# Convolution and state-space mixer layer followed by a mixture of experts

A Trainium2 kernel in raw Bass, and a series of changes to it. Each change is traced through the code, then its result is given.

Each engine runs its own program in one block, and named semaphores order the engines. PE fills eight PSUM banks with the jobs listed in `JOBS`. `take` waits until the earlier job in the same bank has been read, `filled` counts finished jobs, and `act_read` and `dve_read` count the reads. Weights stream through the six-slot `ring`. The depthwise convolution that fills `vv` has 31 taps: DVE's `conv` handles the 256 prompt columns two chunks at a time, while Pool (chunks 0 to 5) and DVE's `conv_seqs` (chunks 6 and 7) handle the 64 sample columns. `conv` also produces the prompt columns of `xc` with 4 taps, before the `mean` matmuls, the state-space part and the experts follow.

## The inputs

The reference program's inputs, by name, type and shape:

~~~text
x_prompt: float32 [1, 256, 1024]
x_sample: float32 [8, 8, 1024]
state_conf_conv: float32 [1, 8, 30, 1024]
state_ssm_conv: float32 [1, 8, 3, 1536]
state_ssm: float32 [1, 8, 16, 64, 128]
ln_mix: float32 [1, 1024]
w_in: float32 [1, 1024, 4624]
conf_dw_w: float32 [1, 31, 1024]
conf_dw_b: float32 [1, 1024]
conf_ln_g: float32 [1, 1024]
conf_ln_b: float32 [1, 1024]
ssm_conv_w: float32 [1, 4, 1536]
ssm_conv_b: float32 [1, 1536]
ssm_dt_bias: float32 [1, 16]
ssm_a_log: float32 [1, 16]
ssm_d: float32 [1, 16]
ssm_norm_g: float32 [1, 1024]
w_out: float32 [1, 2048, 1024]
ln_ffn: float32 [1, 1024]
router_group_w: float32 [1, 1024, 4]
router_group_b: float32 [1, 4]
router_expert_w: float32 [1, 4, 1024, 8]
router_expert_b: float32 [1, 4, 8]
expert_w_gate: float32 [1, 32, 1024, 512]
expert_w_up: float32 [1, 32, 1024, 512]
expert_w_down: float32 [1, 32, 512, 1024]
ln_final: float32 [1024]
~~~

## The kernel

This version passes the check below. Parts that the changes do not touch are left out, as marked.

~~~python
from contextlib import ExitStack
import concourse.bass as bass
from concourse import mybir
ALU = mybir.AluOpType
ACT = mybir.ActivationFunctionType
AX = mybir.AxisListType
F32 = mybir.dt.float32
I32 = mybir.dt.int32
P = 128
D = 1024
KD = D // P
TP = 256
NB, TB = 8, 8
TS = NB * TB
T = TP + TS
TILES = [(0, 128), (128, 128), (256, 64)]
NC = D // P
KW = 31
HIST = KW - 1
SW = 4
SH = SW - 1
H, HD, NS, G = 16, 64, 128, 2
XBC = D + 2 * G * NS
XC_N = XBC // P
C_UA, C_UB, C_Z, C_X, C_DT = 0, D, 2 * D, 3 * D, 3 * D + XBC
SEQ_W = HIST + TB
U_W = HIST + TP + NB * SEQ_W
XSEQ_W = SH + TB
X_W = SH + TP + NB * XSEQ_W
EPS = 1e-6
NE, EG, NG = 32, 8, 4
FE = 512
CAP = 64
MAXPASS = T // CAP
NC_POOL = 6
BIG = 8192.0
R = 6
UNIT = 4096
UNITS = ["ub0", "ua0", "ub1", "ua1", "x0", "x1", "x2", "z0", "z1", "o0", "o1", "o2", "o3"]
N_MIX = len(UNITS)
R_DWB, R_LNG, R_LNB, R_NG, N_PAR = KW, KW + 1, KW + 2, KW + 3, KW + 4
def bank_jobs():
    jobs = [(("xt", r, q), "dve") for r in range(3) for q in range(2)]
    for c in range(NC):
        jobs += [(("in", "b", c), "act")]
        if c == 0:
            jobs += [(("par",), "act"), (("spar",), "act")]
            jobs += [(("cst", h, q), "act") for h in range(2) for q in range(2)]
        jobs += [(("in", "a", c), "act")]
    jobs += [(("in", "dt", 0), "act")]
    for c in range(XC_N):
        jobs += [(("in", "x", c), "act")]
        if c == 0:
            jobs += [(("dtT",), "act")]
        if c == 1:
            jobs += [(("ut", q), "act") for q in range(2)] + [(("us", q), "act") for q in range(2)]
    for c in range(NC):
        jobs += [(("in", "z", c), "act")]
        if c == 1:
            jobs += [(("xtail", q), "act") for q in range(3)] + [(("xs", q), "act") for q in range(3)]
    jobs += [(("mean",), "dve")]
    for r in range(3):
        jobs += [(("xT", r, q), "dve") for q in range(2)] + [(("bT", r), "dve")]
        jobs += [(("acum", r), "dve"), (("cb", r), "dve")]
        jobs += [(("seg", r, q), "dve") for q in range(4)]
        if r == 0:
            jobs += [(("var",), "act")]
        if r > 0:
            jobs += [(("eb", r, q), "act") for q in range(2 if r < 2 else 1)]
        if r == 1:
            jobs += [(("hpT", q), "act") for q in range(2)]
        if r == 1:
            jobs += [(("yo", q), "dve") for q in range(2)]
        if r < 2:
            jobs += [((kind, r, q), "act" if r == 0 else "dve") for kind in ("yd", "st") for q in range(2)]
    jobs += [(("yds",), "dve")]
    jobs += [(("h0T", 0, q), "act") for q in range(2)]
    for c in range(NC):
        if c + 1 < NC:
            jobs += [(("h0T", c + 1, q), "act") for q in range(2)]
        jobs += [(("sts", c, q), "dve") for q in range(2)]
        jobs += [(("yos", c), "dve")]
    jobs += [(("rms",), "act")]
    jobs += [(("rms1",), "act")]
    jobs += [(("out", r, q), "dve") for r in range(2) for q in range(2)] + [(("outs",), "dve")]
    jobs += [(("h2", r, q), "dve") for r in range(3) for q in range(2)]
    jobs += [(("lg",), "dve"), (("rank",), "dve"), (("slots",), "dve")]
    return jobs
JOBS = bank_jobs()
J = {name: n for n, (name, _) in enumerate(JOBS)}
RANK = {}
for _who in ("act", "dve"):
    for _i, _n in enumerate([n for n, (_, who) in enumerate(JOBS) if who == _who]):
        RANK[_n] = _i
def build(nc, A, O):
    hn_dram = nc.dram_tensor("hn_scratch", (T, D), F32).ap()
    ye_dram = nc.dram_tensor("ye_scratch", (T * 4, D // 2), F32).ap()
    with ExitStack() as ctx:
        def sb(name, shape, dt=F32):
            return ctx.enter_context(nc.sbuf_tensor(name, shape, dt))
        sems = {}
        def S(name):
            if name not in sems:
                sems[name] = ctx.enter_context(nc.semaphore("s_" + name))
            return sems[name]
        bank = [ctx.enter_context(nc.psum_tensor(f"bank{i}", [P, 512], F32)) for i in range(8)]
        ring = sb("ring", [P, R, UNIT])
        xt = sb("xt", [P, 3, D])
        xtf = xt[:, :, :].rearrange("p r d -> p (r d)")
        ra = sb("region_a", [P, NC * U_W + KD * T])
        rb = sb("region_b", [P, XC_N * X_W])
        zz = sb("zz", [P, NC, T])
        vv = sb("vv", [P, NC, T])
        xc = sb("xc", [P, XC_N, T])
        yt = sb("yt", [P, NC, T])
        flat = lambda t: t[:, :, :].rearrange("p c t -> p (c t)")
        zf, vf, xcf, yf = flat(zz), flat(vv), flat(xc), flat(yt)
        ident = sb("ident", [P, P])
        tri = sb("tri", [P, P])
# ... lines 120 to 186 left out
        def moe(n):
            at[0] += n
            assert at[0] <= NC * U_W + KD * T
            return ra[:, at[0] - n:at[0]]
# ... lines 191 to 207 left out
        sel0 = r3(moe(3 * CAP))
        wait_word = moe(6)
        M_SSUM, M_G1, M_M1, M_M2, M_E, M_R, M_W1, M_W2, M_S1, M_S2, M_T = range(11)
        def toks(r):
            return slice(TILES[r][0], TILES[r][0] + TILES[r][1])
        def bc(ap, shape):
            return ap.to_broadcast(shape)
        def wait(eng, sem, value):
            if isinstance(value, int) and value <= 0:
                return
            eng.wait_ge(sem, value)
        def wait_apart(eng, sem, value):
            eng.wait_ge(S("ident"), 1)
            eng.wait_ge(sem, value)
        filled = S("filled")
        free = {"act": S("act_read"), "dve": S("dve_read")}
        def take(pe, *name):
            n = J[name]
            if n >= 8:
                pe.wait_ge(free[JOBS[n - 8][1]], RANK[n - 8] + 1)
            return bank[n % 8]
        def got(eng, *name):
            eng.wait_ge(filled, J[name] + 1)
            return bank[J[name] % 8]
        def read_of(name):
            n = J[name]
            return free[JOBS[n][1]], RANK[n] + 1
        def after_read(eng, *name):
            eng.wait_ge(*read_of(name))
        ring_in = [S(f"ring_in{s}") for s in range(R)]
        def landed(eng, unit):
            n = UNITS.index(unit)
            eng.wait_ge(ring_in[n % R], 16 * (n // R + 1))
            return ring[:, n % R, :]
        slot_pre = [len([n for n in range(N_MIX) if n % R == s]) for s in range(R)]
        u_slot = [(N_MIX + m) % R for m in range(R)]
        ctx.enter_context(nc.allow_non_contiguous_dma(reason="small parameters and state rows"))
        block = ctx.enter_context(nc.Block())
        w_in = A["w_in"][0].rearrange("(p k) c -> p k c", k=KD)
        w_out = A["w_out"][0].rearrange("(c p) n -> p c n", p=P)
        def expert_src(m, e):
            w = [A["expert_w_gate"], A["expert_w_up"], A["expert_w_down"]][m % 3]
            v = w[0, bass.ds(e, 1)].rearrange("e a b -> (e a) b")
            return v.rearrange("(p k) f -> p (k f)", p=P)
        @block.sync
        def _(sp_):
            def load_x(r, sem):
                t0, n = TILES[r]
                src = A["x_prompt"][0, t0:t0 + n, :] if r < 2 else A["x_sample"].rearrange("b t d -> (b t) d")
                sp_.dma_start(xt[0:n, r, :], src).then_inc(sem, 16)
            for r in range(3):
                load_x(r, S(f"x_in{r}"))
            sp_.dma_start(lnmix[:, :], A["ln_mix"].rearrange("a (p k) -> (a p) k", k=KD)).then_inc(S("mix_in"), 16)
            last = {"ub0": ("in", "a", 3), "ua0": ("in", "a", 3), "ub1": ("in", "a", 7), "ua1": ("in", "a", 7),
                    "x0": ("in", "x", 3), "x1": ("in", "x", 7), "x2": ("in", "x", 11),
                    "z0": ("in", "z", 3), "z1": ("in", "z", 7)}
            col = {"ub": C_UB, "ua": C_UA, "x": C_X, "z": C_Z}
            def slot_free(n):
                if n >= R:
                    old = UNITS[n - R]
                    if old == "o3":
                        sp_.wait_ge(filled, J[("outs",)] + 1)
                    elif old[0] == "o":
                        sp_.wait_ge(S("wo_used"), int(old[1]) + 1)
                    else:
                        sp_.wait_ge(filled, J[last[old]] + 1)
            for n, unit in enumerate(UNITS):
                slot_free(n)
# ... lines 276 to 278 left out
                else:
                    c0 = col[kind] + 512 * i
                    dst, src = ring[:, n % R, :].rearrange("p (k c) -> p k c", k=KD), w_in[:, :, c0:c0 + 512]
                sp_.dma_start(dst, src).then_inc(ring_in[n % R], 16)
                if n == 1:
                    ld = lambda dst, src: sp_.dma_start(dst, src).then_inc(S("par_in"), 16)
                    ld(pst[0:KW, :], A["conf_dw_w"][0])
                    for row, name in ((R_DWB, "conf_dw_b"), (R_LNG, "conf_ln_g"), (R_LNB, "conf_ln_b"),
# ... lines 287 to 293 left out
            def first_expert_unit(m):
                slot_free(N_MIX + m)
                sp_.dma_start(ring[:, u_slot[m], :], expert_src(m, m // 3)).then_inc(ring_in[u_slot[m]], 16)
# ... lines 297 to 319 left out
            def expert_unit(i, m):
                b = m // 3
                sp_.wait_ge(S("gu_done") if m % 3 < 2 else S("dn_done"), 2 * i + b - 1)
                sp_.dma_start(ring[:, u_slot[m], :], expert_src(m, 2 * i + b)).then_inc(ring_in[u_slot[m]], 16)
            with sp_.Fori(1, NE // 2 - 1) as i:
# ... lines 325 to 342 left out
            for r, (t0, n) in enumerate(TILES):
                sp_.wait_ge(S("y_final"), r + 1)
                dst = O["y_prompt"][0, t0:t0 + n, :] if r < 2 else O["y_sample"].rearrange("b t d -> (b t) d")
                sp_.dma_start(dst, xt[0:n, r, :]).then_inc(S("y_out"), 16)
            sp_.wait_ge(S("y_out"), 48)
            sp_.wait_ge(S("hp_out"), 16)
        @block.gpsimd
        def _(pool):
            own = [0]
            def link(ins):
                own[0] += 1
                ins.then_inc(S("pool_own"), 1)
                pool.wait_ge(S("pool_own"), own[0])
# ... lines 356 to 363 left out
            link(pool.memset(xb[:, :, 0:SH], 0.0))
            sel = lambda o, pat, op, fill, base, cm: pool.affine_select(
                out=o, in_=o, compare_op=op, fill=fill, base=base, pattern=pat, channel_multiplier=cm)
            sel(ident[:, :], [[-1, P]], ALU.not_equal, 1.0, 0, 1).then_inc(S("ident"), 1)
            sel(tri[:, :], [[1, P]], ALU.is_ge, 0.0, 0, -1)
            sel(later[:, :], [[1, P]], ALU.is_ge, 1.0, 0, -1)
            sel(before[:, :], [[-1, P]], ALU.is_ge, 1.0, 0, 1)
            sel(trib[:, :], [[1, TS]], ALU.is_ge, 0.0, 0, -1)
            link(sel(laterb[:, :], [[-1, TS]], ALU.is_gt, 0.0, 0, 1))
            for m in (trib, laterb):
                v = m[:, :].rearrange("p (b i) -> p b i", b=NB)
                link(sel(v, [[-TB, NB], [0, TB]], ALU.is_ge, 0.0, 0, 1))
                link(sel(v, [[TB, NB], [0, TB]], ALU.is_ge, 0.0, TB - 1, -1))
            link(sel(bmask[:, :], [[-TB, NB]], ALU.is_ge, 0.0, 0, 1))
            link(sel(bmask[:, :], [[TB, NB]], ALU.is_ge, 0.0, TB - 1, -1))
            pool.memset(dtk[:, :, :], 0.0).then_inc(S("consts"), 1)
            for c in range(NC):
                b = c % 2
                after_read(pool, "in", "a", c)
                pool.tensor_tensor(u[:, c, HIST:HIST + TP], uac[b][:, 0:TP], sig[b][:, 0:TP], ALU.mult)
                link(pool.tensor_tensor(usc[:, c, :], uac[b][:, TP:T], sig[b][:, TP:T], ALU.mult))
                pool.tensor_copy(u_seq[:, c, :, HIST:], usc[:, c, :].rearrange("p (b t) -> p b t", b=NB))\
                    .then_inc(S("glu"), 1)
            pool.wait_ge(S("glu"), NC)
            pool.wait_ge(*read_of(("cst", 1, 1)))
            w4 = lambda w, k, n: bc(w[:, 0:n, k:k + 1].unsqueeze(3), [P, n, NB, TB])
            acc = vv[:, 0:NC_POOL, TP:T].rearrange("p c (b t) -> p c b t", b=NB)
            tmp4 = tmp[:, 0:NC_POOL * TS].rearrange("p (c b t) -> p c b t", c=NC_POOL, b=NB)
            pool.wait_ge(filled, J[("us", 1)] + 1)
            link(pool.tensor_tensor(acc, u_seq[:, 0:NC_POOL, :, 0:TB], w4(par, 0, NC_POOL), ALU.mult))
            link(pool.tensor_tensor(acc, acc, w4(par, R_DWB, NC_POOL), ALU.add))
            for k in range(1, KW):
                link(pool.tensor_tensor(tmp4, u_seq[:, 0:NC_POOL, :, k:k + TB], w4(par, k, NC_POOL), ALU.mult))
                ins = pool.tensor_tensor(acc, acc, tmp4, ALU.add)
                if k < KW - 1:
                    link(ins)
                else:
                    ins.then_inc(S("conv_s"), 1)
            pool.wait_ge(S("conv_s"), 1)
            after_read(pool, "in", "x", XC_N - 1)
            link(pool.tensor_copy(xb_seq[:, :, :, SH:], xs[:, :, :].rearrange("p c (b t) -> p c b t", b=NB)))
            acc = xc[:, :, TP:T].rearrange("p c (b t) -> p c b t", b=NB)
            tmp4 = tmp.rearrange("p (c b t) -> p c b t", c=XC_N, b=NB)
            pool.wait_ge(S("u_out"), 16 * (1 + NB))
            link(pool.tensor_tensor(acc, xb_seq[:, :, :, 0:TB], w4(spar, 0, XC_N), ALU.mult))
            link(pool.tensor_tensor(acc, acc, w4(spar, SW, XC_N), ALU.add))
            for k in range(1, SW):
                link(pool.tensor_tensor(tmp4, xb_seq[:, :, :, k:k + TB], w4(spar, k, XC_N), ALU.mult))
                ins = pool.tensor_tensor(acc, acc, tmp4, ALU.add)
                if k < SW - 1:
                    link(ins)
                else:
                    ins.then_inc(S("xconv_s"), 1)
            pool.wait_ge(S("xconv_s"), 1)
            pool.wait_ge(S("x_out"), 16 * (1 + SH))
            for r, (t0, n) in enumerate(TILES):
                sg = seg if r < 2 else segs
                pool.wait_ge(S("dte"), r + 1)
                after_read(pool, "xT", r, 1)
# ... lines 423 to 459 left out
            def carry_wait(w):
                pool.tensor_tensor(wait_word[:, w:w + 1], halfrow, halfrow, ALU.add)
            def gather_dma(b):
                pool.indirect_dma_start(gat[b], None, hn_dram[:, :],
                                        bass.IndirectOffsetOnAxis(ap=gcur[b][0:CAP, 0:1], axis=0),
                                        bounds_check=T - 1, oob_is_err=False).then_inc(S(f"gath{b}"), 16)
            def scatter_dma(b, sem):
                pool.indirect_dma_start(ye_dram[:, :], bass.IndirectOffsetOnAxis(ap=scur[b][:, 0:1], axis=0),
                                        yo[b], None, bounds_check=4 * T - 1, oob_is_err=False)\
                    .then_inc(sem, 16)
            pool.tensor_copy(gcur[1], gidx[:, 1:2]).then_inc(S("cur"), 1)
            pool.wait_ge(S("cur"), 1)
            gather_dma(1)
            def expert(i, b):
                e = 2 * i + b
                pool.wait_ge(S("xg_T"), e + 1)
                pool.tensor_copy(gcur[b], gidx[:, bass.ds(e + 2, 1)])
                wait(pool, S(f"scat{b}"), 16 * i)
                pool.tensor_copy(scur[b], sidx[:, bass.ds(e, 1)]).then_inc(S("cur"), 1)
                pool.wait_ge(S("cur"), e + 2)
                carry_wait(0)
                gather_dma(b)
                pool.wait_ge(S("yo"), e + 1)
                carry_wait(1)
                scatter_dma(b, S(f"scat{b}"))
# ... lines 485 to 516 left out
        def _(pe):
# ... lines 518 to 526 left out
            def project(name, unit, c):
                pt = take(pe, *name)
                if unit is None:
                    w, m = wdt, H
                else:
                    w, m = landed(pe, unit).rearrange("p (k c) -> p k c", k=KD)[:, :, P * c:P * c + P], P
                for k in range(KD):
                    ins = pe.matmul(pt[0:m, 0:T], w[:, k, :], ht[:, k, :], start=k == 0, stop=k == KD - 1)
                ins.then_inc(filled, 1)
# ... lines 536 to 562 left out
            for c in range(XC_N):
# ... lines 564 to 570 left out
                if c == 1:
                    pe.wait_ge(S("glu"), NC)
                    for q in range(2):
                        pt = take(pe, "ut", q)
                        for k in range(4):
                            ins = pe.transpose(pt[0:HIST, P * k:P * k + P], u[:, 4 * q + k, TP:TP + HIST],
                                               ident[:, :])
                        ins.then_inc(filled, 1)
                    for q in range(2):
                        pt = take(pe, "us", q)
                        for k in range(4):
                            ins = pe.transpose(pt[0:TS, P * k:P * k + P], usc[:, 4 * q + k, :], ident[:, :])
                        ins.then_inc(filled, 1)
            for c in range(NC):
                project(("in", "z", c), f"z{c // 4}", c % 4)
                if c == 1:
                    after_read(pe, "in", "x", XC_N - 1)
                    for q in range(3):
                        pt = take(pe, "xtail", q)
                        for k in range(4):
                            ins = pe.transpose(pt[0:SH, P * k:P * k + P], xb[:, 4 * q + k, TP:TP + SH], ident[:, :])
                        ins.then_inc(filled, 1)
                    for q in range(3):
                        pt = take(pe, "xs", q)
                        for k in range(4):
                            ins = pe.transpose(pt[0:TS, P * k:P * k + P], xs[:, 4 * q + k, :], ident[:, :])
                        ins.then_inc(filled, 1)
            pe.wait_ge(S("conv"), NC)
            pe.wait_ge(S("conv_s"), 1)
            pe.wait_ge(S("conv_s2"), 1)
            pt = take(pe, "mean")
            for c in range(NC):
                ins = pe.matmul(pt[:, 0:T], ones[:, :], vv[:, c, :], start=c == 0, stop=c == NC - 1)
            ins.then_inc(filled, 1)
            pe.wait_ge(S("xact"), 1)
            for r, (t0, n) in enumerate(TILES):
                m_tri, m_later = (tri, later) if r < 2 else (trib, laterb)
                tt = toks(r)
                for q in range(2):
                    pt = take(pe, "xT", r, q)
                    for k in range(4):
                        ins = pe.transpose(pt[0:n, P * k:P * k + P], xc[:, 4 * q + k, tt], ident[:, :])
                    ins.then_inc(filled, 1)
                pt = take(pe, "bT", r)
                for g in range(G):
                    ins = pe.transpose(pt[0:n, P * g:P * g + P], xc[:, NC + g, tt], ident[:, :])
                ins.then_inc(filled, 1)
                pe.wait_ge(S("dta"), 1)
# ... lines 619 to 693 left out
            def states_T(c):
                pe.wait_ge(S(f"h0_in{c}"), 16)
                for q in range(2):
                    pt = take(pe, "h0T", c, q)
                    for k in range(4):
                        ins = pe.transpose(pt[:, P * k:P * k + P], h0[c][:, 4 * q + k, :], ident[:, :])
                    ins.then_inc(filled, 1)
# ... lines 701 to 719 left out
            def out_rows(c, r, q):
                w = landed(pe, f"o{c // 4}").rearrange("p (c n) -> p c n", c=4)[:, c % 4, 512 * q:512 * q + 512]
                mix = vv[:, c, toks(r)] if c < NC else yt[:, c - NC, toks(r)]
                dst = ob[2 * r + q][:, :] if r < 2 else ob[4][64 * q:64 * q + 64, :]
                return pe.matmul(dst, mix, w, start=c == 0, stop=c == 2 * NC - 1)
            def gated_norm():
                pe.wait_ge(S("ysq"), 1)
                for g, name in enumerate(("rms", "rms1")):
                    pt = take(pe, name)
                    for k in range(4):
                        ins = pe.matmul(pt[:, 0:T], ones[:, :], sq[:, 4 * g + k, :], start=k == 0, stop=k == 3)
                    ins.then_inc(filled, 1)
# ... lines 732 to 772 left out
            def slot_values(pt):
                for n_, (r, w) in enumerate([(r, w) for r in range(3) for w in range(2)]):
                    n = TILES[r][1]
                    ins = pe.matmul(pt[:, 0:3 * NE], osel[0:n, r, w, :],
                                    val[w][0:n, r, :, :].rearrange("p c e -> p (c e)"), start=n_ == 0, stop=n_ == 5)
                return ins
            pe.wait_ge(S("osel"), 1)
            slot_values(take(pe, "slots")).then_inc(filled, 1)
            after_read(pe, "slots")
            pe.wait_ge(free["act"], len([1 for _, who in JOBS if who == "act"]))
            def tokens_T(b):
                for k in range(KD):
                    ins = pe.transpose(bank[2 + b][:, CAP * k:CAP * k + CAP], gat[b][:, k:D:KD], ident[0:CAP, 0:CAP])
                return ins
            def carry_wait(b):
                pe.transpose(bank[2 + b][:, 0:P], ident[:, :], ident[:, :])
            def gate_up(b, wg, wu):
                for k in range(KD):
                    st = dict(start=k == 0, stop=k == KD - 1)
                    pe.matmul(bank[b][0:CAP, :], xgt[b][:, k, :], wg[:, FE * k:FE * k + FE], **st)
                    ins = pe.matmul(bank[b][CAP:P, :], xgt[b][:, k, :], wu[:, FE * k:FE * k + FE], **st)
                return ins
            def hidden_T(b):
                for k in range(4):
                    ins = pe.transpose(bank[4 + b][:, CAP * k:CAP * k + CAP], hid[b][:, k:FE:4], ident[0:CAP, 0:CAP])
                return ins
            def down(b, wd):
                for k in range(4):
                    for q in range(2):
                        ins = pe.matmul(bank[6 + b][CAP * q:CAP * q + CAP, :], hidt[b][:, k, :],
                                        wd[:, D * k + 512 * q:D * k + 512 * q + 512], start=k == 0, stop=k == 3)
                return ins
# ... lines 805 to 812 left out
            tokens_T(0).then_inc(S("xg_T"), 1)
            def expert(i, b, last=False):
                e = 2 * i + b
                m = [u_slot[3 * b + j] for j in range(3)]
# ... lines 817 to 822 left out
                pe.wait_ge(S("xgt"), e + 1)
                wait(pe, S("hid"), e - 1)
                gate_up(b, gate, ring[:, m[1], :]).then_inc(S("gu_done"), 1)
                pe.wait_ge(S(f"gath{1 - b}"), 16 * (i + 1))
                wait(pe, S("xgt"), e)
                carry_wait(1 - b)
                tokens_T(1 - b).then_inc(S("xg_T"), 1)
                wait_apart(pe, S("hid"), e + 1)
                wait(pe, S("hidt"), e - 1)
                hidden_T(b).then_inc(S("hid_T"), 1)
                pe.wait_ge(ring_in[m[2]], 16 * (slot_pre[m[2]] + 1) + 16 * i)
                pe.wait_ge(S("hidt"), e + 1)
                wait(pe, S("yo"), e - 1)
                down(b, ring[:, m[2], :]).then_inc(S("dn_done"), 1)
            for b in range(2):
# ... lines 838 to 844 left out
            with pe.If(over > CAP):
                pe.wait_ge(S("xgt"), NE + 1)
                pe.wait_ge(S("yo"), NE)
                with pe.Fori(0, MAXPASS - 1) as q:
                    pe.wait_ge(S("sl_osel"), q + 1)
                    slot_values(bank[0]).then_inc(S("sl_slots"), 1)
                    wait_apart(pe, S("sl_idx"), q + 1)
                    with pe.Fori(0, NE) as e:
# ... lines 853 to 864 left out
        def _(act):
# ... lines 866 to 871 left out
            act.activation(rst[:, 0:3], ssq[:, 0:3], ACT.Sqrt, scale=1.0 / D, bias=ssq[:, 7:8]).then_inc(S("rt"), 1)
            ld = lambda dst, src: act.dma_start(dst, src).then_inc(S("ssm_in"), 16)
            row = lambda name, n: A[name][0:1, :].to_broadcast([P, n])
            ld(dtb[:, :], row("ssm_dt_bias", H))
# ... lines 876 to 912 left out
            act.activation(dtr, pt[0:H, 0:T], ACT.Copy).then_inc(free["act"], 1)
            def rows_out(dst, pt, q):
                act.activation(dst[:, 512 * q:512 * q + 512], pt[0:dst.shape[0], :], ACT.Copy)\
                    .then_inc(free["act"], 1)
            for c in range(XC_N):
                pt = got(act, "in", "x", c)
                act.activation(xb[:, c, SH:SH + TP], pt[:, 0:TP], ACT.Copy)
                act.activation(xs[:, c, :], pt[:, TP:T], ACT.Copy).then_inc(free["act"], 1)
                if c == 0:
                    pt = got(act, "dtT")
# ... lines 923 to 926 left out
                if c == 1:
# ... lines 928 to 933 left out
                    for b in range(NB):
                        act.dma_start(O["new_conf_conv_sample"][0, b, HIST - TB:HIST, :],
                                      us_rows[TB * b:TB * b + TB, :]).then_inc(S("u_out"), 16)
            for c in range(NC):
                pt = got(act, "in", "z", c)
# ... lines 939 to 959 left out
            act.wait_ge(S("x_out"), 16 * (1 + SH))
            act.activation(yt[:, :, :], vv[:, :, :], ACT.Square).then_inc(S("vsq"), 1)
            c4 = lambda t: t[:, :].rearrange("p (c i) -> p c i", c=4)
            for r, (t0, n) in enumerate(TILES):
# ... lines 964 to 1029 left out
            def expert(i, b):
                e = 2 * i + b
                act.wait_ge(S("gu_done"), e + 1)
                wait(act, S("hid"), e - 1)
                act.activation(sil[b], bank[b][0:CAP, :], ACT.Silu).then_inc(S("sil"), 1)
                act.wait_ge(S("hid_T"), e + 1)
                wait(act, S("dn_done"), e - 1)
                act.activation(hidt[b], bank[4 + b][:, 0:4 * CAP].rearrange("p (k s) -> p k s", k=4), ACT.Copy)\
                    .then_inc(S("hidt"), 1)
# ... lines 1039 to 1044 left out
            with act.If(over > CAP):
                with act.Fori(0, MAXPASS - 1) as q:
                    with act.Fori(0, NE) as e:
                        n = q * NE + e
                        act.wait_ge(S("sl_gu"), n + 1)
                        act.activation(sil[0], bank[0][0:CAP, :], ACT.Silu).then_inc(S("sl_sil"), 1)
                        act.wait_ge(S("sl_hT"), n + 1)
                        act.activation(hidt[0], bank[4][:, 0:4 * CAP].rearrange("p (k s) -> p k s", k=4), ACT.Copy)\
# ... lines 1053 to 1063 left out
        def _(dve):
            own = [0]
            def link(ins):
                own[0] += 1
                ins.then_inc(S("dve_own"), 1)
                dve.wait_ge(S("dve_own"), own[0])
            tt_ = lambda out, a, b, op: dve.tensor_tensor(out, a, b, op)
            stt = lambda out, a, s_, b, op0, op1: dve.scalar_tensor_tensor(out=out, in0=a, scalar=s_, in1=b,
                                                                           op0=op0, op1=op1)
            dve.wait_ge(S("rt"), 1)
            link(dve.reciprocal(rst[:, 3:6], rst[:, 0:3]))
            for r, (t0, n) in enumerate(TILES):
                dve.tensor_scalar(xt[0:n, r, :], xt[0:n, r, :], rst[0:n, 3 + r:4 + r], None, ALU.mult)\
                    .then_inc(S("xn"), 1)
            dve.wait_ge(S("mix_in"), 16)
            for r, (t0, n) in enumerate(TILES):
                for q in range(2):
                    pt = got(dve, "xt", r, q)
                    v = pt[:, :].rearrange("p (k t) -> p k t", k=4)[:, :, 0:n]
                    tt_(ht[:, 4 * q:4 * q + 4, toks(r)], v,
                        bc(lnmix[:, 4 * q:4 * q + 4].unsqueeze(2), [P, 4, n]), ALU.mult).then_inc(free["dve"], 1)
            def conv(src, dst, w, bias_row, taps, chunks, ready, sem, step):
                n = 0
                for c0 in range(0, chunks, 2):
                    ready(c0 + 1)
                    for k in range(taps):
                        for c in (c0, c0 + 1):
                            v, o = src[:, c, k:k + TP], dst[:, c, 0:TP]
                            if k == 0:
                                ins = dve.tensor_scalar(o, v, w[:, c, 0:1], w[:, c, bias_row:bias_row + 1],
                                                        ALU.mult, ALU.add)
                            else:
                                dve.wait_ge(step, n if k == taps - 1 and c > c0 else n - 1)
                                ins = stt(o, v, w[:, c, k:k + 1], o, ALU.mult, ALU.add)
                            if k < taps - 1:
                                ins.then_inc(step, 1)
                                n += 1
                            else:
                                ins.then_inc(sem, 1)
            after_read(dve, "par")
            conv(u, vv, par, R_DWB, KW, NC, lambda c: dve.wait_ge(S("glu"), c + 1), S("conv"), S("tap"))
            after_read(dve, "dtT")
            dve.wait_ge(S("ssm_in"), 16 * 5)
            dve.wait_ge(S("consts"), 1)
            link(tt_(dtk[:, :, :], dtk[:, :, :], bc(dtb[:, :].unsqueeze(1), [P, 3, H]), ALU.add))
            d48 = dtk[:, :, :].rearrange("p r h -> p (r h)")
            stt(sp[:, 0, :], d48, -1.0, d48, ALU.mult, ALU.max).then_inc(S("dt_abs"), 1)
            dve.wait_ge(S("u_out"), 16 * (1 + NB))
            conv(xb, xc, spar, SW, SW, XC_N, lambda c: after_read(dve, "in", "x", c), S("xconv"), S("xtap"))
            seqs = lambda t, c: t[:, c, TP:T].rearrange("p (b t) -> p b t", b=NB)
            def conv_seqs(src, dst, w, bias_row, taps, chunks, sem, step):
                n = 0
                for k in range(taps):
                    for c in chunks:
                        v, o = src[:, c, :, k:k + TB], seqs(dst, c)
                        if k == 0:
                            ins = dve.tensor_scalar(o, v, w[:, c, 0:1], w[:, c, bias_row:bias_row + 1],
                                                    ALU.mult, ALU.add)
                        else:
                            dve.wait_ge(step, n - len(chunks) + 1)
                            ins = stt(o, v, w[:, c, k:k + 1], o, ALU.mult, ALU.add)
                        ins.then_inc(step, 1)
                        n += 1
                dve.wait_ge(step, n)
                dve.sem_inc(sem, 1)
            dve.wait_ge(filled, J[("us", 1)] + 1)
            after_read(dve, "cst", 1, 1)
            conv_seqs(u_seq, vv, par, R_DWB, KW, range(NC_POOL, NC), S("conv_s2"), S("stap"))
            dve.wait_ge(S("dt_exp"), 1)
            link(dve.tensor_scalar(sp[:, 2, :], sp[:, 1, :], 2.0, None, ALU.add))
            link(dve.reciprocal(sp[:, 2, :], sp[:, 2, :]))
            link(tt_(sp[:, 1, :], sp[:, 1, :], sp[:, 2, :], ALU.mult))
            link(tt_(sp[:, 2, :], sp[:, 1, :], sp[:, 1, :], ALU.mult))
            link(dve.tensor_scalar(sp[:, 3, :], sp[:, 2, :], 1.0 / 17, None, ALU.mult))
            for k in (15, 13, 11, 9, 7, 5, 3):
                link(stt(sp[:, 3, :], sp[:, 3, :], 1.0 / k, sp[:, 2, :], ALU.add, ALU.mult))
            link(stt(sp[:, 3, :], sp[:, 3, :], 1.0, sp[:, 1, :], ALU.add, ALU.mult))
            link(dve.tensor_scalar(sp[:, 4, :], d48, 0.0, None, ALU.max))
            link(stt(d48, sp[:, 3, :], 2.0, sp[:, 4, :], ALU.mult, ALU.add))
            stt(dta[:, :, :], dtk[:, :, :], -1.0, bc(alog[:, :].unsqueeze(1), [P, 3, H]), ALU.mult, ALU.mult)\
                .then_inc(S("dta"), 1)
            pt = got(dve, "mean")
            stt(vv[:, :, :], bc(pt[:, 0:T].unsqueeze(1), [P, NC, T]), -1.0 / D, vv[:, :, :], ALU.mult, ALU.add)\
                .then_inc(free["dve"], 1)
            after_read(dve, "mean")
            dve.sem_inc(S("v_mean"), 1)
            for r, (t0, n) in enumerate(TILES):
                sg, m_tri = (seg, tri) if r < 2 else (segs, trib)
                for q in range(2):
                    pt = got(dve, "xT", r, q)
# ... lines 1154 to 1158 left out
                pt = got(dve, "acum", r)
                dve.tensor_scalar(na[0:n, :], pt[0:n, 0:2 * H], -1.0, None, ALU.mult).then_inc(free["dve"], 1)
                pt = got(dve, "cb", r)
                tt_(cbm[0:n, :, 0:n], pt[0:n, 0:2 * P].rearrange("p (g i) -> p g i", g=G)[:, :, 0:n],
# ... lines 1163 to 1176 left out
                if r == 0:
                    after_read(dve, "var")
                    link(dve.reciprocal(yt[:, 0, :], yt[:, 0, :]))
                    tt_(vv[:, :, :], vv[:, :, :], bc(yt[:, 0:1, :], [P, NC, T]), ALU.mult).then_inc(S("v_norm"), 1)
                c4 = lambda t: t[:, :].rearrange("p (c i) -> p c i", c=4)
                if r == 1:
# ... lines 1183 to 1205 left out
            pt = got(dve, "yds")
            dve.tensor_copy(yt[:, :, TP:T], pt[:, :].rearrange("p (c i) -> p c i", c=NC)).then_inc(free["dve"], 1)
            after_read(dve, "yds")
            after_read(dve, "eb", 2, 0)
            for c in range(NC):
# ... lines 1211 to 1221 left out
                if c >= 1:
                    dve.wait_ge(S("dve_own"), own[0])
                tt_(ebs[:, c, :], ebs[:, c, :], pt[:, 0:TS], ALU.mult).then_inc(free["dve"], 1)
                after_read(dve, "yos", c)
                ins = tt_(yt[:, c, TP:T], yt[:, c, TP:T], ebs[:, c, :], ALU.add)
# ... lines 1227 to 1270 left out
            def col(n):
                return cols[:, n, :]
            def wide(n, w):
                return bc(cols[:, n, :].unsqueeze(2), [P, 3, w])
            def first_max(vals, w, mx, out, desc, tmp_):
                link(dve.tensor_reduce(col(mx), vals, AX.X, ALU.max))
                link(tt_(tmp_, vals, wide(mx, w), ALU.is_equal))
                link(tt_(tmp_, tmp_, bc(desc.unsqueeze(1), [P, 3, w]), ALU.mult))
                link(dve.tensor_reduce(col(M_T), tmp_, AX.X, ALU.max))
                link(tt_(out, tmp_, wide(M_T, w), ALU.is_equal))
# ... lines 1281 to 1324 left out
            def slot_select():
                for r in range(3):
                    for w, m in enumerate((M_S1, M_S2)):
                        ins = dve.tensor_scalar(osel[:, r, w, :], slotno, cols[:, m, r:r + 1], None, ALU.is_equal)
                return ins
            def slot_indices(pt):
                dve.tensor_scalar(gidx[:, 0:NE], pt[:, 0:NE], BIG, None, ALU.add)
                dve.tensor_scalar(sidx[:, 0:NE], pt[:, NE:2 * NE], 2.0, halfrow, ALU.mult, ALU.add)
                return dve.tensor_copy(wsl[:, 0:NE], pt[:, 2 * NE:3 * NE])
# ... lines 1334 to 1344 left out
            def tokens(b):
                return tt_(xgt[b], bank[2 + b][:, :].rearrange("p (k s) -> p k s", k=KD),
                           bc(lnffn[:, :].unsqueeze(2), [P, KD, CAP]), ALU.mult)
# ... lines 1348 to 1353 left out
            def expert(i, b):
                e = 2 * i + b
                dve.wait_ge(S("sil"), e + 1)
                wait(dve, S("hid_T"), e - 1)
                tt_(hid[b], sil[b], bank[b][CAP:P, :], ALU.mult).then_inc(S("hid"), 1)
                dve.wait_ge(S("xg_T"), e + 2)
                wait(dve, S("gu_done"), e)
                tokens(1 - b).then_inc(S("xgt"), 1)
                dve.wait_ge(S("dn_done"), e + 1)
                wait(dve, S(f"scat{b}"), 16 * i)
                dve.tensor_scalar(yo[b], bank[6 + b][:, :], wsl[:, bass.ds(e, 1)], None, ALU.mult)\
                    .then_inc(S("yo"), 1)
# ... lines 1366 to 1371 left out
            with dve.If(over > CAP):
                dve.wait_ge(S("scat0"), 16 * NE // 2)
                with dve.Fori(0, MAXPASS - 1) as q:
# ... lines 1375 to 1380 left out
                    dve.wait_ge(S("sl_slots"), q + 1)
                    slot_indices(bank[0]).then_inc(S("sl_idx"), 1)
                    wait_apart(dve, S("sl_idx"), q + 1)
                    with dve.Fori(0, NE) as e:
# ... lines 1385 to 1387 left out
                        dve.wait_ge(S("sl_sil"), n + 1)
                        tt_(hid[0], sil[0], bank[0][CAP:P, :], ALU.mult).then_inc(S("sl_hid"), 1)
                        dve.wait_ge(S("sl_dn"), n + 1)
                        dve.tensor_scalar(yo[0], bank[6][:, :], wsl[:, bass.ds(e, 1)], None, ALU.mult)\
                            .then_inc(S("sl_y"), 1)
            def add_experts(r):
                n = TILES[r][1]
                dve.wait_ge(S(f"ye_in{r}"), 16)
                link(tt_(xt[0:n, r, :], xt[0:n, r, :], ring[0:n, r, 0:D], ALU.add))
                tt_(xt[0:n, r, :], xt[0:n, r, :], ring[0:n, r, D:2 * D], ALU.add).then_inc(S("x3"), 1)
            def final_norm(r):
                n = TILES[r][1]
                dve.wait_ge(S("rt3"), r + 1)
                link(dve.reciprocal(rst[:, 3 + r:4 + r], rst[:, r:r + 1]))
                stt(xt[0:n, r, :], xt[0:n, r, :], rst[0:n, 3 + r:4 + r], gfin[0:n, :], ALU.mult, ALU.mult)\
                    .then_inc(S("y_final"), 1)
# ... lines 1404 to 1410 left out
_INS = ["x_prompt", "x_sample", "state_conf_conv", "state_ssm_conv", "state_ssm", "ln_mix", "w_in", "conf_dw_w",
# ... lines 1412 to 1414 left out
_OUTS = [("y_prompt", (1, TP, D)), ("y_sample", (NB, TB, D)), ("new_conf_conv_prompt", (1, 1, HIST, D)),
# ... lines 1416 to 1418 left out
def kernel(**inputs):
# ... lines 1420 to 1424 left out
    for name in _INS:
        a = _np.ascontiguousarray(inputs[name])
        arrays[f"in_{name}"] = a
        ins[name] = nc.dram_tensor(f"in_{name}", a.shape, mybir.dt.from_np(a.dtype), kind="ExternalInput").ap()
    for name, shape in _OUTS:
        outs[name] = nc.dram_tensor(f"out_{name}", shape, F32, kind="ExternalOutput").ap()
# ... lines 1431 to 1434 left out
~~~

## The check

Each version is built for the chip and then run in the instruction-level simulator with its race detector on. The run must end, and the outputs must be finite and agree with the reference within bounds. A version can fail by a data race (a PSUM bank conflict among them), a semaphore race, a deadlock, NaN or inf, wrong values, a read of memory that it has not written, or a refusal by the build. The simulator fills memory that was never written with NaN and refuses most reads of bytes that still belong to an earlier tile.

## Change 1, to the kernel above

~~~diff
--- before.py
+++ after.py
@@ -32,7 +32,6 @@
 FE = 512
 CAP = 64
 MAXPASS = T // CAP
-NC_POOL = 6
 BIG = 8192.0
 R = 6
 UNIT = 4096
@@ -88,6 +87,16 @@
     return jobs
 JOBS = bank_jobs()
 J = {name: n for n, (name, _) in enumerate(JOBS)}
+N_CONV = J[("mean",)]
+def bank_table():
+    banks, prev, last = [], [], {}
+    for n in range(len(JOBS)):
+        b = n % 6 if n < N_CONV else (n - N_CONV) % 8
+        banks.append(b)
+        prev.append(last.get(b))
+        last[b] = n
+    return banks, prev
+BANK, PREV = bank_table()
 RANK = {}
 for _who in ("act", "dve"):
     for _i, _n in enumerate([n for n, (_, who) in enumerate(JOBS) if who == _who]):
@@ -223,12 +232,12 @@
         free = {"act": S("act_read"), "dve": S("dve_read")}
         def take(pe, *name):
             n = J[name]
-            if n >= 8:
-                pe.wait_ge(free[JOBS[n - 8][1]], RANK[n - 8] + 1)
-            return bank[n % 8]
+            if PREV[n] is not None:
+                pe.wait_ge(free[JOBS[PREV[n]][1]], RANK[PREV[n]] + 1)
+            return bank[BANK[n]]
         def got(eng, *name):
             eng.wait_ge(filled, J[name] + 1)
-            return bank[J[name] % 8]
+            return bank[BANK[J[name]]]
         def read_of(name):
             n = J[name]
             return free[JOBS[n][1]], RANK[n] + 1
@@ -387,13 +396,13 @@
             pool.wait_ge(S("glu"), NC)
             pool.wait_ge(*read_of(("cst", 1, 1)))
             w4 = lambda w, k, n: bc(w[:, 0:n, k:k + 1].unsqueeze(3), [P, n, NB, TB])
-            acc = vv[:, 0:NC_POOL, TP:T].rearrange("p c (b t) -> p c b t", b=NB)
-            tmp4 = tmp[:, 0:NC_POOL * TS].rearrange("p (c b t) -> p c b t", c=NC_POOL, b=NB)
+            acc = vv[:, 0:NC, TP:T].rearrange("p c (b t) -> p c b t", b=NB)
+            tmp4 = tmp[:, 0:NC * TS].rearrange("p (c b t) -> p c b t", c=NC, b=NB)
             pool.wait_ge(filled, J[("us", 1)] + 1)
-            link(pool.tensor_tensor(acc, u_seq[:, 0:NC_POOL, :, 0:TB], w4(par, 0, NC_POOL), ALU.mult))
-            link(pool.tensor_tensor(acc, acc, w4(par, R_DWB, NC_POOL), ALU.add))
+            link(pool.tensor_tensor(acc, u_seq[:, 0:NC, :, 0:TB], w4(par, 0, NC), ALU.mult))
+            link(pool.tensor_tensor(acc, acc, w4(par, R_DWB, NC), ALU.add))
             for k in range(1, KW):
-                link(pool.tensor_tensor(tmp4, u_seq[:, 0:NC_POOL, :, k:k + TB], w4(par, k, NC_POOL), ALU.mult))
+                link(pool.tensor_tensor(tmp4, u_seq[:, 0:NC, :, k:k + TB], w4(par, k, NC), ALU.mult))
                 ins = pool.tensor_tensor(acc, acc, tmp4, ALU.add)
                 if k < KW - 1:
                     link(ins)
@@ -597,7 +606,6 @@
                         ins.then_inc(filled, 1)
             pe.wait_ge(S("conv"), NC)
             pe.wait_ge(S("conv_s"), 1)
-            pe.wait_ge(S("conv_s2"), 1)
             pt = take(pe, "mean")
             for c in range(NC):
                 ins = pe.matmul(pt[:, 0:T], ones[:, :], vv[:, c, :], start=c == 0, stop=c == NC - 1)
@@ -1088,13 +1096,15 @@
                     ready(c0 + 1)
                     for k in range(taps):
                         for c in (c0, c0 + 1):
-                            v, o = src[:, c, k:k + TP], dst[:, c, 0:TP]
+                            v, acc = src[:, c, k:k + TP], bank[6 + c % 2][:, 0:TP]
+                            o = acc if k < taps - 1 else dst[:, c, 0:TP]
                             if k == 0:
+                                wait(dve, sem, c - 1)
                                 ins = dve.tensor_scalar(o, v, w[:, c, 0:1], w[:, c, bias_row:bias_row + 1],
                                                         ALU.mult, ALU.add)
                             else:
                                 dve.wait_ge(step, n if k == taps - 1 and c > c0 else n - 1)
-                                ins = stt(o, v, w[:, c, k:k + 1], o, ALU.mult, ALU.add)
+                                ins = stt(o, v, w[:, c, k:k + 1], acc, ALU.mult, ALU.add)
                             if k < taps - 1:
                                 ins.then_inc(step, 1)
                                 n += 1
@@ -1109,26 +1119,8 @@
             d48 = dtk[:, :, :].rearrange("p r h -> p (r h)")
             stt(sp[:, 0, :], d48, -1.0, d48, ALU.mult, ALU.max).then_inc(S("dt_abs"), 1)
             dve.wait_ge(S("u_out"), 16 * (1 + NB))
+            dve.wait_ge(S("conv"), NC)
             conv(xb, xc, spar, SW, SW, XC_N, lambda c: after_read(dve, "in", "x", c), S("xconv"), S("xtap"))
-            seqs = lambda t, c: t[:, c, TP:T].rearrange("p (b t) -> p b t", b=NB)
-            def conv_seqs(src, dst, w, bias_row, taps, chunks, sem, step):
-                n = 0
-                for k in range(taps):
-                    for c in chunks:
-                        v, o = src[:, c, :, k:k + TB], seqs(dst, c)
-                        if k == 0:
-                            ins = dve.tensor_scalar(o, v, w[:, c, 0:1], w[:, c, bias_row:bias_row + 1],
-                                                    ALU.mult, ALU.add)
-                        else:
-                            dve.wait_ge(step, n - len(chunks) + 1)
-                            ins = stt(o, v, w[:, c, k:k + 1], o, ALU.mult, ALU.add)
-                        ins.then_inc(step, 1)
-                        n += 1
-                dve.wait_ge(step, n)
-                dve.sem_inc(sem, 1)
-            dve.wait_ge(filled, J[("us", 1)] + 1)
-            after_read(dve, "cst", 1, 1)
-            conv_seqs(u_seq, vv, par, R_DWB, KW, range(NC_POOL, NC), S("conv_s2"), S("stap"))
             dve.wait_ge(S("dt_exp"), 1)
             link(dve.tensor_scalar(sp[:, 2, :], sp[:, 1, :], 2.0, None, ALU.add))
             link(dve.reciprocal(sp[:, 2, :], sp[:, 2, :]))
~~~

The change moves `conv`'s partial sums to banks 6 and 7, assigns banks through `BANK` and `PREV`, and gives Pool the sample convolution of all `NC` chunks, dropping `conv_seqs`. Two things are to be checked: whether banks 6 and 7 belong to `conv` alone until its last tap in `xc`, and whether `S("conv_s")` covers every sample column of `vv` that the `mean` matmuls read.

`J[("mean",)]` is 60. Jobs 0 to 59 get `n % 6`, and later ones `(n - 60) % 8`. The first jobs in banks 6 and 7 are 66 and 67, `("seg", 0, 0)` and `("seg", 0, 1)`. Their `PREV` is None, but they follow `bT` of tile 0, and PE passes `pe.wait_ge(S("dta"), 1)` there. DVE issues the `dta` instruction behind every tap into `xc` on a strict FIFO queue, so that count covers the last tap. Within `conv`, chunk `c` waits for count `c - 1` of `sem`, which is the last tap of chunk `c - 2`, and `dve.wait_ge(S("conv"), NC)` separates the two calls.

Pool's `acc` now spans all eight chunks of `vv[:, 0:NC, TP:T]`. Its `tmp4` takes 512 columns of a `tmp` that is later viewed as 768. The add at `k == 30` writes the eight chunks in one instruction and alone increments `conv_s`. PE waits for it and for `conv` at 8, so sample and prompt columns are both complete. `conv_s2` has lost its increment and its wait together.

Verdict: it passes the check.

Result: the version passed the check.

## Change 2, to the kernel above

~~~diff
--- before.py
+++ after.py
@@ -88,6 +88,16 @@
     return jobs
 JOBS = bank_jobs()
 J = {name: n for n, (name, _) in enumerate(JOBS)}
+N_CONV = J[("mean",)]
+def bank_table():
+    banks, prev, last = [], [], {}
+    for n in range(len(JOBS)):
+        b = n % 6 if n < N_CONV else (n - N_CONV) % 8
+        banks.append(b)
+        prev.append(last.get(b))
+        last[b] = n
+    return banks, prev
+BANK, PREV = bank_table()
 RANK = {}
 for _who in ("act", "dve"):
     for _i, _n in enumerate([n for n, (_, who) in enumerate(JOBS) if who == _who]):
@@ -223,12 +233,12 @@
         free = {"act": S("act_read"), "dve": S("dve_read")}
         def take(pe, *name):
             n = J[name]
-            if n >= 8:
-                pe.wait_ge(free[JOBS[n - 8][1]], RANK[n - 8] + 1)
-            return bank[n % 8]
+            if PREV[n] is not None:
+                pe.wait_ge(free[JOBS[PREV[n]][1]], RANK[PREV[n]] + 1)
+            return bank[BANK[n]]
         def got(eng, *name):
             eng.wait_ge(filled, J[name] + 1)
-            return bank[J[name] % 8]
+            return bank[BANK[J[name]]]
         def read_of(name):
             n = J[name]
             return free[JOBS[n][1]], RANK[n] + 1
@@ -1088,13 +1098,15 @@
                     ready(c0 + 1)
                     for k in range(taps):
                         for c in (c0, c0 + 1):
-                            v, o = src[:, c, k:k + TP], dst[:, c, 0:TP]
+                            v, acc = src[:, c, k:k + TP], bank[6 + c % 2][:, 0:TP]
+                            o = acc if k < taps - 1 else dst[:, c, 0:TP]
                             if k == 0:
+                                wait(dve, sem, c - 1)
                                 ins = dve.tensor_scalar(o, v, w[:, c, 0:1], w[:, c, bias_row:bias_row + 1],
                                                         ALU.mult, ALU.add)
                             else:
                                 dve.wait_ge(step, n if k == taps - 1 and c > c0 else n - 1)
-                                ins = stt(o, v, w[:, c, k:k + 1], o, ALU.mult, ALU.add)
+                                ins = stt(o, v, w[:, c, k:k + 1], acc, ALU.mult, ALU.add)
                             if k < taps - 1:
                                 ins.then_inc(step, 1)
                                 n += 1
@@ -1109,6 +1121,7 @@
             d48 = dtk[:, :, :].rearrange("p r h -> p (r h)")
             stt(sp[:, 0, :], d48, -1.0, d48, ALU.mult, ALU.max).then_inc(S("dt_abs"), 1)
             dve.wait_ge(S("u_out"), 16 * (1 + NB))
+            dve.wait_ge(S("conv"), NC)
             conv(xb, xc, spar, SW, SW, XC_N, lambda c: after_read(dve, "in", "x", c), S("xconv"), S("xtap"))
             seqs = lambda t, c: t[:, c, TP:T].rearrange("p (b t) -> p b t", b=NB)
             def conv_seqs(src, dst, w, bias_row, taps, chunks, sem, step):
~~~

The change keeps `conv`'s partial sums in banks 6 and 7 and takes the banks of all jobs from `BANK` and `PREV`. Two things are to be checked: whether no job that `take` places in bank 6 or 7 starts before both `conv` calls have finished there, and whether each first tap overwrites a bank only after the last tap that reads it.

`bank_table` puts jobs 0 to 59 in banks 0 to 5, since `N_CONV` is 60. From `mean` on, the bank is `(n - 60) % 8`: `mean` has 0, the two `xT` jobs 1 and 2, `bT` 3, `acum` 4, `cb` 5, and the first two `seg` jobs 6 and 7. Before those two PE passes `pe.wait_ge(S("dta"), 1)`. The `dta` instruction stands behind both `conv` calls and `conv_seqs` in DVE's strict FIFO queue, so the banks are free by then. `take` and `got` both use `BANK`, and `PREV` names the previous job in the same bank, always an earlier one.

Chunks 0 and 1 of a call pass `wait(dve, sem, c - 1)` at once, with -1 and 0. For `vv` the banks are unused then; for `xc`, `dve.wait_ge(S("conv"), NC)` has seen all eight last taps. Chunk 2 waits for count 1, the last tap of chunk 0, and chunk 3 for count 2. Every later tap reads `acc`, including the last, and the waits on `step` cover its previous write.

Verdict: it passes the check.

Result: the version passed the check.

## Change 3, to the kernel above

~~~diff
--- before.py
+++ after.py
@@ -597,7 +597,6 @@
                         ins.then_inc(filled, 1)
             pe.wait_ge(S("conv"), NC)
             pe.wait_ge(S("conv_s"), 1)
-            pe.wait_ge(S("conv_s2"), 1)
             pt = take(pe, "mean")
             for c in range(NC):
                 ins = pe.matmul(pt[:, 0:T], ones[:, :], vv[:, c, :], start=c == 0, stop=c == NC - 1)
~~~

The change removes PE's wait on `S("conv_s2")` before the `mean` matmuls. Two things are to be checked: whether the remaining waits order those matmuls after the writes of `conv_seqs` to `vv[:, NC_POOL:NC, TP:T]`, and whether the later in-place subtraction of the mean from `vv` on DVE is ordered after those same writes.

The `mean` matmuls read `vv[:, c, :]`, all 320 columns of a chunk. `conv` writes columns 0 to 255 of eight chunks and increments `conv`. Pool writes columns 256 to 319 of chunks 0 to 5 and increments `conv_s`. `conv_seqs` on DVE writes those columns of chunks 6 and 7, waits for its 62 taps, and increments `conv_s2`. PE now waits for `conv` at 8 and `conv_s` at 1. DVE completes the eight `conv` counts ahead of the taps into `xc`, and `conv_seqs` comes after those. `take` adds a wait for the read of job 52, `("xs", 1)`, which ACT counts. None of these covers `conv_seqs`.

The subtraction `stt(vv[:, :, :], ...)` is on DVE, behind `dve.wait_ge(step, n)` with `n` at 62, so it is ordered after those writes.

The matmul with `c == 6` is not. It reads columns 256 to 319 of chunk 6 while DVE's taps into them, through the last one, are unordered against it. That is a data race on `vv`.

Verdict: it fails with a data race.

Result: the version failed with a data race.

~~~text
RaceCondition: Single-core race (core 0)
READ(vv) without proper synchronization with prior op WRITE(vv) which is DVE instruction #369, but this READ is only synchronized with DVE instructions through #258.
Prior Instruction I-3539 : DVE TensorScalarPtr wait:S[s_stap]>=59 out=[dt.float32@vv_set+2176:[[2560, 128], [1, 64]]] in=[dt.float32@region_a_set+3856:[[7280, 128], [38, 8], [1, 8]], dt.float32@par_set+240:[[280, 128], [1, 1]], dt.float32@vv_set+2176:[[2560, 128], [1, 64]]] op0=AluOpType.mult reverse0=False op1=AluOpType.add reverse1=False apply_transpose=False is_tensor_scalar_addr=False is_scalar_tensor_tensor=True is_tensor_tensor_scan=False negate_second_output=False  update:S[s_stap]++1
[cut]
~~~

## Change 4, on top of change 1

~~~diff
--- before.py
+++ after.py
@@ -1099,7 +1099,6 @@
                             v, acc = src[:, c, k:k + TP], bank[6 + c % 2][:, 0:TP]
                             o = acc if k < taps - 1 else dst[:, c, 0:TP]
                             if k == 0:
-                                wait(dve, sem, c - 1)
                                 ins = dve.tensor_scalar(o, v, w[:, c, 0:1], w[:, c, bias_row:bias_row + 1],
                                                         ALU.mult, ALU.add)
                             else:
~~~

The change removes `wait(dve, sem, c - 1)` before the first tap of each chunk in `conv`. Two things are to be checked: whether the first tap of chunk `c` overwrites `bank[6 + c % 2]` only after the last tap of chunk `c - 2` has read it, and whether the waits on `step` still order each tap after the write of `acc` that it reads.

In the first pair, taps 0 to 29 of chunks 0 and 1 give `S("tap")` 60 increments. Chunk 0's last tap reads bank 6, writes `vv` and increments `S("conv")` instead. Chunk 1's last tap waits for `tap` at 60, which is chunk 1's own tap 29, issued before chunk 0's last tap. `ready` then waits for `glu` at 4, a count by Pool. The next instruction, chunk 2's first tap, writes bank 6, and no wait on DVE has counted the last tap that reads it.

The waits on `step` still do their work. After chunks 2 and 3 have had their first taps, `n` is 62, and chunk 2's second tap waits for 61, its own first tap. They order reads of `acc` after its writes, but not the reuse of a bank.

The Trainium skill's page "PSUM — Partial Sum Buffer" calls VectorE's queue strict FIFO, so on a chip chunk 1's whole last tap stands between the read and the write. The check wants a semaphore between them, and finds a data race on bank 6.

Verdict: it fails with a data race.

Result: the version failed with a data race.

~~~text
RaceCondition: Single-core race (core 0)
WRITE(bank6) without proper synchronization with prior op READ(bank6) which is DVE instruction #71, but this WRITE is only synchronized with DVE instructions through #70.
Prior Instruction I-2949 : DVE TensorScalarPtr wait:S[s_tap]>=59 out=[dt.float32@vv_set:[[2560, 128], [1, 256]]] in=[dt.float32@region_a_set+30:[[7280, 128], [1, 256]], dt.float32@par_set+30:[[280, 128], [1, 1]], dt.float32@bank6_set:[[512, 128], [1, 256]]] op0=AluOpType.mult reverse0=False op1=AluOpType.add reverse1=False apply_transpose=False is_tensor_scalar_addr=False is_scalar_tensor_tensor=True is_tensor_tensor_scan=False negate_second_output=False  update:S[s_conv]++1
[cut]
~~~

## Change 5, on top of change 1

~~~diff
--- before.py
+++ after.py
@@ -1119,7 +1119,6 @@
             d48 = dtk[:, :, :].rearrange("p r h -> p (r h)")
             stt(sp[:, 0, :], d48, -1.0, d48, ALU.mult, ALU.max).then_inc(S("dt_abs"), 1)
             dve.wait_ge(S("u_out"), 16 * (1 + NB))
-            dve.wait_ge(S("conv"), NC)
             conv(xb, xc, spar, SW, SW, XC_N, lambda c: after_read(dve, "in", "x", c), S("xconv"), S("xtap"))
             dve.wait_ge(S("dt_exp"), 1)
             link(dve.tensor_scalar(sp[:, 2, :], sp[:, 1, :], 2.0, None, ALU.add))
~~~

The change removes DVE's wait on `S("conv")` between the two `conv` calls. Two things are to be checked: whether the first taps into banks 6 and 7 for `xc` are ordered after the last taps for `vv` that read those banks, and whether `wait(dve, sem, c - 1)` on `S("xconv")` orders the reuse of each bank by the later chunks.

Chunks 6 and 7 of `vv` are the last to read banks 6 and 7. The next DVE instruction after that call, waits aside, is the add on `dtk` inside `link`, which increments `S("dve_own")` and then holds DVE at `dve.wait_ge(S("dve_own"), own[0])`, with `own[0]` at 2 after the earlier `link` on the reciprocal. The Trainium skill's page "PSUM — Partial Sum Buffer" describes VectorE's queue as strict FIFO, and the add stands behind both last taps. Its count therefore shows that they are done, and the first taps for `xc` come after that wait. PE keeps its own `pe.wait_ge(S("conv"), NC)` before `mean`.

In the second call `sem` is `S("xconv")`. Chunks 0 and 1 have the values -1 and 0, for which `wait` returns at once, and the `dve_own` wait already covers them. Chunk 2 waits for 1, given by the last tap of chunk 0 in bank 6, and chunk 3 for 2, given by chunk 1 in bank 7. This continues to chunk 11, which waits for 10, so each reuse of a bank follows its last read.

Verdict: it passes the check.

Result: the version passed the check.

## Change 6, to the kernel above

This one passes the check and is taken as given; later changes start from it.

~~~diff
--- before.py
+++ after.py
@@ -88,6 +88,16 @@
     return jobs
 JOBS = bank_jobs()
 J = {name: n for n, (name, _) in enumerate(JOBS)}
+N_CONV = J[("mean",)]
+def bank_table():
+    banks, prev, last = [], [], {}
+    for n in range(len(JOBS)):
+        b = n % 6 if n < N_CONV else (n - N_CONV) % 8
+        banks.append(b)
+        prev.append(last.get(b))
+        last[b] = n
+    return banks, prev
+BANK, PREV = bank_table()
 RANK = {}
 for _who in ("act", "dve"):
     for _i, _n in enumerate([n for n, (_, who) in enumerate(JOBS) if who == _who]):
~~~

## Change 7, on top of change 6

~~~diff
--- before.py
+++ after.py
@@ -1098,13 +1098,14 @@
                     ready(c0 + 1)
                     for k in range(taps):
                         for c in (c0, c0 + 1):
-                            v, o = src[:, c, k:k + TP], dst[:, c, 0:TP]
+                            v, acc = src[:, c, k:k + TP], bank[6 + c % 2][:, 0:TP]
+                            o = acc if k < taps - 1 else dst[:, c, 0:TP]
                             if k == 0:
                                 ins = dve.tensor_scalar(o, v, w[:, c, 0:1], w[:, c, bias_row:bias_row + 1],
                                                         ALU.mult, ALU.add)
                             else:
                                 dve.wait_ge(step, n if k == taps - 1 and c > c0 else n - 1)
-                                ins = stt(o, v, w[:, c, k:k + 1], o, ALU.mult, ALU.add)
+                                ins = stt(o, v, w[:, c, k:k + 1], acc, ALU.mult, ALU.add)
                             if k < taps - 1:
                                 ins.then_inc(step, 1)
                                 n += 1
~~~

The change makes `conv` accumulate in `bank[6 + c % 2]` through `acc` and write `dst` at the last tap, while `take` and `got` keep `n % 8`. Two things are to be checked: whether the first tap of each chunk is ordered after the last tap that reads the same bank, and whether no job occupies bank 6 or 7 while `conv` accumulates there.

Chunk 0's last tap reads bank 6 and increments `conv`; chunk 2's first tap writes bank 6 again. Between them DVE waits for `tap` at 60, which was reached by chunk 1's tap 29, and for `glu` at 4, which Pool counts. Neither counts chunk 0's last tap, so this reuse has no semaphore order.

`take` still returns `bank[n % 8]`. Job 22, `("in", "b", 5)`, falls to bank 6, where `take` waits only for ACT's read of job 14, `("in", "b", 1)`. `conv` starts at `glu` 2, for which Pool has awaited the read of job 15, so job 14 is read before the first tap. For job 22 `take` holds nothing back on behalf of DVE, while chunk 0 runs 30 taps in bank 6.

The unordered reuse lies behind all 62 taps of the first pair, but PE's write for job 22 can meet bank 6 inside that pair. The Trainium skill's page "PSUM — Partial Sum Buffer" makes two engines on one bank and quadrant at once a collision, and that is what PE and DVE cause in bank 6.

Verdict: it fails with a data race.

Result: the version failed with a data race.

~~~text
PsumBankConflict: PSUM bank conflict (core 0): PE WRITE(bank6) and the earlier DVE WRITE(bank6) both use PSUM bank 6, partitions 0-31, and nothing orders them: the earlier instruction is DVE instruction #59 and engine PE is only synchronized with DVE instructions through #10. Two engines may not access one 2048-byte PSUM bank within the same 32-partition quadrant at the same time, reads included and whether or not their bytes overlap (here partitions 0-127 on DVE and 0-127 on PE): the bank is one single-ported RAM per partition and the hardware does not arbitrate. On trn2 the NEFF runs to completion and NRT reports TRAINIUM_NC_ERROR_TYPE_PSUM_COLLISION (NRT_EXEC_COMPLETED_WITH_ERR, code 1004), a colliding read can return corrupted data and a colliding Activation or DVE write is mostly dropped; measured for every pairing of a PE write, an Activation read or write and a DVE read or write in one block, clean across quadrants and across banks. Order the two with a semaphore wait, or put them on different banks. (neuron-cc's scheduler fences such pairs, in a pass concourse does not run; Tile serializes the accesses to each PSUM bank.)
[cut]
~~~
